# A change to a kernel

A Trainium2 kernel in Tile. Each change is traced through the code before it is run; then its result is given, and at the end why.

## The inputs

From the reference program:

~~~python
D_MODEL = 1024
BATCH = 1
SEQ = 1024
DEPTH = 1
DEC_BATCH = 1
DEC_SEQ = 256
PAST_LEN = 128
DN_HEADS = 4
DN_DK = 128
DN_DV = 128
DN_QK = DN_HEADS * DN_DK
DN_V = DN_HEADS * DN_DV
DN_CHUNK = 64
CONV_K = 5
DN_CONV_CH = 2 * DN_QK + DN_V
SG_GROUPS = 4
SG_GROUP_DIM = 128
SG_WIDTH = SG_GROUPS * SG_GROUP_DIM
SG_CHUNK = 128
N_MEM = 256
XA_HEADS = 4
XA_HEAD_DIM = D_MODEL // XA_HEADS
D_FF = ((8 * D_MODEL + 3 * 256 - 1) // (3 * 256)) * 256
N_IN = DN_CONV_CH + 4 * DN_HEADS + DN_V + 2 * SG_WIDTH + 2 * D_MODEL
EPS = 1e-6
kernel_name = 'hybrid_deltanet_gmlp_memxattn_encoder'
_drawn_inputs = setup_inputs
def setup_inputs(seed: int = 0) -> dict:
    key = jax.random.key(seed)
    ks = iter(jax.random.split(key, 48))
    f32 = jnp.float32
    nrm = lambda shape, fan: jax.random.normal(next(ks), shape, f32) * (fan ** -0.5)
    gain = lambda shape: 1.0 + 0.02 * jax.random.normal(next(ks), shape, f32)
    small = lambda shape: 0.02 * jax.random.normal(next(ks), shape, f32)
    nl = DEPTH
    a_log = jnp.log(jax.random.uniform(next(ks), (nl, 2, DN_HEADS), f32, 1.0, 16.0))
    dt = jnp.exp(jax.random.uniform(next(ks), (nl, 2, DN_HEADS), f32, np.log(1e-3), np.log(1e-1)))
    dt_bias = dt + jnp.log(-jnp.expm1(-dt))
    return {
        'x_prompt': jax.random.normal(next(ks), (BATCH, SEQ, D_MODEL), f32),
        'x_sample': jax.random.normal(next(ks), (DEC_BATCH, DEC_SEQ, D_MODEL), f32),
        'mem_prompt': jax.random.normal(next(ks), (BATCH, N_MEM, D_MODEL), f32),
        'mem_sample': jax.random.normal(next(ks), (DEC_BATCH, N_MEM, D_MODEL), f32),
        'norm_mix_w': gain((nl, D_MODEL)),
        'w_in': nrm((nl, D_MODEL, N_IN), D_MODEL),
        'conv_w': nrm((nl, CONV_K, DN_CONV_CH), CONV_K),
        'dn_a_log': a_log,
        'dn_dt_bias': dt_bias,
        'dn_norm_w': gain((nl, DN_DV)),
        'w_up_a': nrm((nl, DN_V, D_MODEL), DN_V),
        'sg_ln_w': gain((nl, SG_WIDTH)),
        'sg_ln_b': small((nl, SG_WIDTH)),
        'sg_w': nrm((nl, SG_GROUPS, SG_CHUNK, SG_CHUNK), SG_CHUNK),
        'sg_b': small((nl, SG_GROUPS, SG_CHUNK)),
        'w_up_b': nrm((nl, SG_WIDTH, D_MODEL), SG_WIDTH),
        'w_out': nrm((nl, D_MODEL, D_MODEL), D_MODEL),
        'norm_xa_w': gain((nl, D_MODEL)),
        'norm_mem_w': gain((nl, D_MODEL)),
        'xa_w_q': nrm((nl, D_MODEL, D_MODEL), D_MODEL),
        'xa_w_kv': nrm((nl, D_MODEL, 2 * D_MODEL), D_MODEL),
        'xa_w_o': nrm((nl, D_MODEL, D_MODEL), D_MODEL),
        'norm_ffn_w': gain((nl, D_MODEL)),
        'ffn_w_gate_up': nrm((nl, D_MODEL, 2 * D_FF), D_MODEL),
        'ffn_w_down': nrm((nl, D_FF, D_MODEL), D_FF),
        'final_norm_w': gain((D_MODEL,)),
    }
def setup_inputs(seed=0):
    import zlib
    import numpy as np
    out = dict(_drawn_inputs(seed))
    spreads = {}
    factors = {'norm_mix_w': 3.59,
     'dn_norm_w': 7.843,
     'sg_ln_w': 7.599,
     'sg_ln_b': 8.0,
     'sg_b': 8.0,
     'norm_xa_w': 8.0,
     'norm_mem_w': 8.0,
     'norm_ffn_w': 15.284,
     'final_norm_w': 7.883}
    for name, (base, spread) in spreads.items():
        noise = np.random.default_rng([zlib.crc32(name.encode()), seed]).standard_normal(out[name].shape)
        drawn = base * np.exp(spread * noise) if base else spread * noise
        out[name] = __import__('jax').numpy.asarray(drawn.astype(out[name].dtype))
    for name, factor in factors.items():
        out[name] = (out[name] * factor).astype(out[name].dtype)
    return out
~~~

## The kernel

This version passes the check below. Parts that the changes do not touch are left out, as marked.

~~~python
import math
from contextlib import ExitStack
import concourse.bass as bass
import concourse.tile as tile
from concourse import mybir
from concourse._compat import with_exitstack
F32 = mybir.dt.float32
F32R = mybir.dt.float32r
I32 = mybir.dt.int32
AF = mybir.ActivationFunctionType
ALU = mybir.AluOpType
AX = mybir.AxisListType
PSUM = bass.MemoryType.PSUM
DRAM = bass.MemoryType.DRAM
P = 128
D = 1024
KT = D // P
NP, NS = 1024, 256
NTOK = NP + NS
NCH = NTOK // P
# ... lines 21 to 24 left out
BLOCKS = ((0, 512), (512, 512), (1024, 256))
# ... lines 26 to 30 left out
S_MIX, S_XA, S_MEM, S_FFN, S_FIN, S_CONV, S_DNW, S_LNW, S_LNB = 0, 8, 16, 24, 32, 40, 100, 101, 105
# ... lines 32 to 36 left out
class Side:
    def __init__(self, gen, at):
        self.gen, self.at = gen, at
class Trunk:
    def __init__(self, ctx, tc, a):
        self.ctx, self.tc, self.a = ctx, tc, a
        self.nc = tc.nc
        self.clock = 0.0
        self.sides = []
        self.order, self.taken, self.split_done, self.loaded = [], 0, 0, 0
        self.raws, self.tiles = {}, {}
        self.pending = {}
        self.lo_vector = False
    def pump(self):
        for s in list(self.sides):
            while s.at <= self.clock:
# ... lines 53 to 58 left out
    def main(self, gen):
        for _ in gen:
            self.pump()
    def side(self, gen):
        s = Side(gen, self.clock)
        self.sides.append(s)
        return s
    def finish(self, *which):
        while any(s in self.sides for s in which):
            self.clock = max(self.clock, min(s.at for s in self.sides))
            self.pump()
    def until(self, s, ready):
        while not ready():
# ... lines 72 to 82 left out
    def mm3(self, ps, pairs, start=True, stop=True, more=False):
        last = len(pairs) - 1
        for i, (wh, wl, xh, xl) in enumerate(pairs):
            self.mm(ps, wh, xh, start and i == 0, False, more)
            self.mm(ps, wh, xl, False, False, more)
            self.mm(ps, wl, xh, False, stop and i == last, more)
            yield 0
    def tr(self, out, x, ident):
        self.clock += 64
        self.nc.tensor.transpose(out, x, ident)
    def split(self, hi, lo, src, eng=None):
        self.nc.scalar.activation(hi, src, AF.Copy)
        (eng or self.nc.vector).tensor_tensor(out=lo, in0=src, in1=f32(hi), op=ALU.subtract)
# ... lines 96 to 109 stand in the diff
            p = getattr(self, key)
            hi = p.tile([P, 1024], F32R, tag="whi", name="whi")
            lo = p.tile([P, 1024], F32R, tag="wlo", name="wlo")
            self.split(hi, lo, self.raws.pop(j), self.nc.vector if self.lo_vector else self.nc.gpsimd)
            self.tiles[j] = (hi, lo)
            self.split_done += 1
    def take(self):
        i = self.taken
        self.taken += 1
        self.split_w(i)
        self.load(i + 1)
        return self.tiles.pop(i)
    def ahead(self):
        self.split_w(self.taken)
        self.load(self.taken + 1)
@with_exitstack
def trunk_kernel(ctx: ExitStack, tc: tile.TileContext, a):
    nc = tc.nc
    V, S, G, T, SY = nc.vector, nc.scalar, nc.gpsimd, nc.tensor, nc.sync
    K = Trunk(ctx, tc, a)
    mm, mm3, tr, split = K.mm, K.mm3, K.tr, K.split
    def pool(name, bufs=1, **kw):
        if kw.get("space") != DRAM:
            kw["reuse_waits"] = "tile"
        return tc.tile_pool(name=name, bufs=bufs, **kw)
    cp = ctx.enter_context(pool("const"))
    wp = K.wp = ctx.enter_context(pool("w", 2))
    hp = ctx.enter_context(pool("h"))
    pm = ctx.enter_context(pool("pm", 4, space=PSUM))
    pq = ctx.enter_context(pool("pq", 4, space=PSUM))
    dp = ctx.enter_context(pool("dram", space=DRAM))
    ctx.enter_context(tc.manual_schedule(engines={nc.tensor.engine}))
# ... lines 142 to 144 left out
    for h in range(HEADS):
        for kind in range(3):
            plan.append(("conv", kind, h))
            plan += [("gate", i) for i in fills[n : n + FILL[h][kind]]]
            n += FILL[h][kind]
    plan += [("gate", i) for i in fills[n:]]
    order = [(a["w_u"][g], "wp") for g in range(4)]
    for job in plan:
        if job[0] == "conv":
            order.append((a["w_qkv"][job[1] * 4 + job[2]], "wp"))
        elif job[0] == "gate":
            order.append((a["w_g"][job[1]], "wp"))
    order += [(a["w_k"][m], "wp") for m in range(KT)]
# ... lines 158 to 167 stand in the diff
    tri = [cst[:, C_TRI + d * P : C_TRI + (d + 1) * P] for d in range(2)]
    neg = [cst[:, C_NEG + d * P : C_NEG + (d + 1) * P] for d in range(2)]
    m64, m128 = cst[:, C_M64 : C_M64 + P], cst[:, C_M128 : C_M128 + P]
    bdm = cst[:, C_BD : C_BD + 4]
    one = cst[:, C_ONE : C_ONE + 1]
    def bank(p=pq, tag="b"):
        return p.tile([P, 512], F32, tag=tag, name="bank")
    def wk(w, k, m=P):
        return w[0][:, k * m : (k + 1) * m], w[1][:, k * m : (k + 1) * m]
    def rsqrt(y, x, scratch):
        V.tensor_scalar(out=y.bitcast(I32), in0=x.bitcast(I32), scalar1=-0.5, scalar2=float(0x5F3759DF), op0=ALU.mult, op1=ALU.add)
        for _ in range(3):
            V.scalar_tensor_tensor(out=scratch, in0=y, scalar=-0.5, in1=x, op0=ALU.mult, op1=ALU.mult)
# ... lines 181 to 189 stand in the diff
            if apart:
                self.apart = self.p.tile([P, 512], F32, tag="nsq", name="nsq", bufs=3)[:, : self.n]
                S.activation(self.apart, x, AF.Square)
            elif self.k == 0:
                S.activation(self.acc, x, AF.Square)
            else:
                sq = self.p.tile([P, 512], F32, tag="nsq", name="nsq", bufs=3)[:, : self.n]
                S.activation(sq, x, AF.Square)
                (eng or V).tensor_tensor(out=self.acc, in0=self.acc, in1=sq, op=ALU.add)
            self.k += 1
        def rest(self, xk, wcol, sink, pace=1300, shared=(), lag=1500, ks=range(KT), inplace=False, ready=None, halves=1, lag2=2800):
            p, n = self.p, self.n
            nb = n // P
            yield lag
            pc = bank()
            parts = [self.acc[:, i * n : (i + 1) * n] for i in range(halves)]
            if self.apart is not None:
                parts.append(self.apart)
            for c in range(nb):
                for t in parts:
                    mm(pc[:, c : c + 1], t[:, c * P : (c + 1) * P], one, t is parts[0], t is parts[-1])
            y = p.tile([P, 4], F32, tag="nst", name="nst", bufs=2)[:, :nb]
            ms, sc = pc[:, 4 : 4 + nb], pc[:, 8 : 8 + nb]
            V.tensor_scalar(out=ms, in0=pc[:, :nb], scalar1=1.0 / D, scalar2=EPS, op0=ALU.mult, op1=ALU.add)
            rsqrt(y, ms, sc)
            yield lag2
            pb = bank()
            for c in range(nb):
                mm(pb[:, c * P : (c + 1) * P], y[:, c : c + 1].to_broadcast([P, P]), ident)
            while ready is not None and not ready():
                yield 300
            if shared:
                rb = self.acc
                S.activation(rb, pb[:, :n], AF.Copy)
            for k in ks:
                if k in shared:
                    S.activation(xk(k), xk(k), AF.Copy, scale=sm[:, wcol + k : wcol + k + 1])
                    G.tensor_tensor(out=xk(k), in0=xk(k), in1=rb, op=ALU.mult)
                    sink(k, xk(k))
                    continue
                t = xk(k) if shared or inplace else p.tile([P, 512], F32, tag="nsq", name="nt", bufs=3)[:, :n]
                V.scalar_tensor_tensor(out=t, in0=xk(k), scalar=sm[:, wcol + k : wcol + k + 1], in1=pb[:, :n], op0=ALU.mult, op1=ALU.mult)
                sink(k, t)
                yield pace * n / 512
    def norm(p, xk, n, wcol, sink, pace=1300, step=700, lag=1500):
        nm = Norm(p, n)
# ... lines 236 to 238 left out
        yield from nm.rest(xk, wcol, sink, pace, lag=lag)
    def to_h(h, b):
        return lambda k, t: split(h[b][0][:, k, :], h[b][1][:, k, :], t, V if k % 2 else G)
    def act_tiles(p=None):
        p = p or hp
        return [
            (
                p.tile([P, KT, n], F32R, tag=f"hi{b}", name=f"hi{b}"),
                p.tile([P, KT, n], F32R, tag=f"lo{b}", name=f"lo{b}"),
            )
            for b, (_, n) in enumerate(BLOCKS)
        ]
    def proj(ps, w, h, b, ks=range(KT)):
        if (id(h), b) in K.pending:
            K.finish(K.pending.pop((id(h), b)))
        hi, lo = h[b]
        yield from mm3(ps, [(*wk(w, k), hi[:, k, :], lo[:, k, :]) for k in ks], ks[0] == 0, ks[-1] == KT - 1)
    def tile_of(h, evac):
        w = K.take()
        for b, (t0, n) in enumerate(BLOCKS):
# ... lines 259 to 277 left out
        for i, raw in enumerate(raws):
            SY.dma_start(raw, a["w_sv"][half][:, i * 1056 : (i + 1) * 1056])
        return raws
    def sv_split(half, raws):
        lo = svp.tile([P, 8 * 264], F32R, tag="lo", name="svl")
        hi = svp.tile([P, 8 * 264], F32R, tag="hi", name="svh")
        for i, raw in enumerate(raws):
            sl = slice(i * 1056, (i + 1) * 1056)
            split(hi[:, sl], lo[:, sl], raw, V if i else G)
        sv.append((hi, lo))
    xs = hp.tile([P, KT, NS], F32, tag="lo1", name="xs")
# ... lines 289 to 328 left out
    V.tensor_scalar(out=h05, in0=sm[:, S_DNW : S_DNW + 9], scalar1=0.5, scalar2=None, op0=ALU.mult)
    dnw05, lnw05, lnb05 = h05[:, 0:1], h05[:, 1:5], h05[:, 5:9]
    def gelu2(p, ps, out, n, accum=None):
        t = p.tile([P, 512], F32, tag="gt", name="gt", bufs=3)[:, :n]
        S.activation(t, ps, AF.Square)
        V.scalar_tensor_tensor(out=t, in0=t, scalar=1.0 / GELU_C, in1=ps, op0=ALU.add, op1=ALU.mult)
        S.activation(t, t, AF.Tanh, scale=GELU_S * GELU_C)
        V.scalar_tensor_tensor(out=out, in0=t, scalar=1.0, in1=ps, op0=ALU.add, op1=ALU.mult, accum_out=accum)
    sp = ses.enter_context(pool("sg"))
    ab = sp.tile([P, NCH, 16], F32, name="ab")
# ... lines 339 to 350 left out
        V.tensor_tensor(out=mu[:, cs], in0=s0[:, cs], in1=s1[:, cs], op=ALU.add)
        V.tensor_scalar(out=scr[:, cs], in0=mu[:, cs], scalar1=-1.0 / 512, scalar2=None, op0=ALU.mult)
        V.tensor_scalar(out=mu[:, cs], in0=mu[:, cs], scalar1=1.0 / 512, scalar2=None, op0=ALU.mult)
# ... lines 354 to 356 left out
        V.tensor_scalar(out=var[:, cs], in0=var[:, cs], scalar1=1.0 / 512, scalar2=4.0 * EPS, op0=ALU.mult, op1=ALU.add)
# ... lines 358 to 376 left out
        V.tensor_tensor(out=r_, in0=ab[:, :, 8:16], in1=rows[:, 8:16].unsqueeze(1).to_broadcast([P, NCH, 8]), op=ALU.add)
        V.scalar_tensor_tensor(out=z, in0=r_, scalar=-1.0, in1=r_, op0=ALU.mult, op1=ALU.max)
        S.activation(z, z, AF.Exp, scale=-1.0)
        yield 1500
        V.tensor_scalar(out=s_, in0=z, scalar1=2.0, scalar2=None, op0=ALU.add)
        V.reciprocal(s_, s_)
        V.tensor_tensor(out=s_, in0=s_, in1=z, op=ALU.mult)
        V.tensor_tensor(out=q_, in0=s_, in1=s_, op=ALU.mult)
        V.tensor_scalar(out=p_, in0=q_, scalar1=1.0 / 17, scalar2=None, op0=ALU.mult)
        for j in (15, 13, 11, 9, 7, 5, 3):
            V.scalar_tensor_tensor(out=p_, in0=p_, scalar=1.0 / j, in1=q_, op0=ALU.add, op1=ALU.mult)
        V.scalar_tensor_tensor(out=p_, in0=p_, scalar=1.0, in1=s_, op0=ALU.add, op1=ALU.mult)
        V.tensor_scalar(out=r_, in0=r_, scalar1=0.0, scalar2=None, op0=ALU.max)
        V.scalar_tensor_tensor(out=p_, in0=p_, scalar=2.0, in1=r_, op0=ALU.mult, op1=ALU.add)
# ... lines 391 to 408 left out
    def sgv(b):
        if b < 2:
            K.until(norms, lambda: b in done)
        for half in (0, 1):
            w = sv[half]
            nv = 264 if half == 0 else 248
            for c in range(4 * b, min(4 * b + 4, NCH)):
                cs = slice((c % 4) * P, (c % 4 + 1) * P)
                hi, lo = x_h[b]
# ... lines 418 to 425 left out
                acc = (s0 if half == 0 else s1)[:, c : c + 1]
# ... lines 427 to 432 left out
        V.tensor_scalar(out=bias2, in0=bias2, scalar1=0.5, scalar2=None, op0=ALU.mult)
# ... lines 434 to 438 left out
        t0, n = BLOCKS[b]
        while lns[b] in K.sides:
# ... lines 441 to 449 left out
        V.tensor_tensor(out=ug, in0=ug, in1=mx, op=ALU.mult)
# ... lines 451 to 453 left out
        t0, n = BLOCKS[b]
        if len(ws) == g:
            ws.append(K.take())
        ps = bank(pm)[:, :n]
# ... lines 458 to 478 left out
    K.lo_vector = True
# ... lines 480 to 483 left out
        V.scalar_tensor_tensor(out=mine[:, i : i + 1], in0=bdm[:, x : x + 1], scalar=-1.0, in1=bdm[:, y : y + 1], op0=ALU.mult, op1=ALU.subtract)
    def gs():
        return qp.tile([P, 514], F32, tag="gs", name="gs", bufs=3)
    def conv_tile(kind, h, out):
        w = K.take()
        acc = qp.tile([P, NP], F32, tag=f"cv{kind}", name="acc", bufs=1 if kind == 2 else 2)
        wc = S_CONV + 5 * (kind * 4 + h)
        def conv(raw, dst, n):
            for j in range(5):
                wj = sm[:, wc + j : wc + j + 1]
                src = raw[:, j : j + n]
# ... lines 495 to 503 left out
        def after():
# ... lines 505 to 511 left out
            smp = gs()[:, :NS]
# ... lines 513 to 521 left out
        for b, (t0, n) in enumerate(BLOCKS):
# ... lines 523 to 540 left out
    def big(tag, bufs=1):
# ... lines 542 to 546 left out
    def dn_batch(bi, qkv, chains):
# ... lines 548 to 588 left out
        V.tensor_scalar(out=scr, in0=ssk, scalar1=4.0 * EPS, scalar2=None, op0=ALU.add)
        rsqrt(r, scr, r2)
        V.tensor_tensor(out=r2, in0=r, in1=r, op=ALU.mult)
        V.scalar_tensor_tensor(out=iv, in0=r, scalar=0.5, in1=scr, op0=ALU.mult, op1=ALU.mult)
# ... lines 593 to 596 left out
        for hf in range(2):
            hs = slice(4 * hf, 4 * hf + 4)
            pa = bank()
# ... lines 600 to 669 left out
        V.tensor_scalar(out=ssq, in0=pc[:, :8], scalar1=4.0 * EPS, scalar2=EPS * P, op0=ALU.add, op1=ALU.mult)
        V.tensor_tensor(out=X[0], in0=X[0], in1=X[1], op=ALU.add)
# ... lines 672 to 687 left out
        for x, src in ((1, 0), (0, 2)):
# ... lines 689 to 707 left out
        halves = [slice(4 * hf, 4 * hf + 4) for hf in range(2)]
# ... lines 709 to 814 left out
        V.scalar_tensor_tensor(out=ms, in0=sso, scalar=1.0 / P, in1=ssq, op0=ALU.mult, op1=ALU.add)
        rsqrt(t_, ms, sso)
        yield ROOT[bi]
        V.tensor_tensor(out=o, in0=o, in1=t_.unsqueeze(2).to_broadcast([P, 8, P]), op=ALU.mult)
# ... lines 819 to 832 left out
        S.activation(t, ps, AF.Tanh, scale=0.5)
# ... lines 834 to 840 left out
        for b, (t0, n) in enumerate(BLOCKS):
# ... lines 842 to 852 left out
            t = qp.tile([P, NP], F32, tag=f"cv{kind}", name="acc", bufs=1 if kind == 2 else 2)
# ... lines 854 to 856 left out
    def sample():
        yield from wait_for("vw", HEADS - 1)
        yield from dn_batch(HEADS, sample_qkv(), CHAINS)
# ... lines 860 to 878 left out
        raw = qp.tile([P, 518], F32, tag="craw", name="mraw", bufs=3)[:, :512]
# ... lines 880 to 883 left out
    mhi = hp.tile([P, KT, 512], F32R, tag="hi0", name="mhi")
    mlo = hp.tile([P, KT, 512], F32R, tag="lo0", name="mlo")
# ... lines 886 to 889 left out
    stage = hp.tile([P, 4, 512], F32, tag="lo2", name="stage")
# ... lines 891 to 898 left out
    def load_yb():
        for b, (t0, n) in enumerate(BLOCKS):
            hi, lo = yb_h[b]
            for k in range(4):
                raw = staging(n)
                SY.dma_start(raw, ybd[k, :, t0 : t0 + n])
                split(hi[:, k, :], lo[:, k, :], raw, V)
                yield 2000
    def mem_k(m):
        w = K.take()
        ps = bank(pm)
        for k in range(KT):
# ... lines 911 to 915 left out
            if k == 0:
                K.ahead()
# ... lines 918 to 920 left out
    def mem_v(h):
        pss = [bank(pm)[:, :256] for _ in range(4)]
        for i in range(2):
            w = K.take()
            for c in range(4):
                cs = slice(c * P, (c + 1) * P)
                for k in range(4):
                    wh, wl = wk(w, k, 256)
                    xh, xl = mhi[:, 4 * i + k, cs], mlo[:, 4 * i + k, cs]
                    for j, (l, r) in enumerate(((xh, wh), (xl, wh), (xh, wl))):
                        mm(pss[c], l, r, i == 0 and k == 0 and j == 0, i == 1 and k == 3 and j == 2)
                    yield 0
                if c == 0:
                    K.ahead()
                if i:
                    t = staging(256)
                    S.activation(t, pss[c], AF.Copy)
# ... lines 938 to 942 left out
    def gate_load():
        if len(gates) < len(jobs):
            m, b = jobs[len(gates)]
            t0, n = BLOCKS[b]
            tb = staging(n)
            SY.dma_start(tb, gtd[8 + m, :, t0 : t0 + n])
            gates.append(tb)
    def up_b():
        gate_load()
        for j, (m, b) in enumerate(jobs):
# ... lines 953 to 955 left out
            t0, n = BLOCKS[b]
            hi, lo = yb_h[b]
            ps = bank(pm)[:, :n]
            yield from mm3(ps, [(*half_wk(w, m % 2, k), hi[:, k, :], lo[:, k, :]) for k in range(4)])
            if m % 2 == 0 and b == 1:
                K.ahead()
            V.scalar_tensor_tensor(out=gates[j], in0=gates[j], scalar=1.0, in1=ps, op0=ALU.add, op1=ALU.mult)
            S.dma_start(tbd[m, :, t0 : t0 + n], gates[j])
    y_h = []
    ues = ExitStack()
    def load_ya():
        des.close()
        up = K.up = ues.enter_context(pool("up"))
        for b, (t0, n) in enumerate(BLOCKS):
# ... lines 970 to 978 stand in the diff
        def finish(b, k, t):
            hi, lo = y_h[b]
            V.tensor_tensor(out=t[0], in0=t[0], in1=t[1], op=ALU.mult)
            split(hi[:, k : k + 2, :], lo[:, k : k + 2, :], t[0], V)
        todo = [(b, k) for b in range(3) for k in (0, 2)]
        for i, x in enumerate(todo):
            load(*x)
            yield YA
# ... lines 987 to 992 stand in the diff
        for m in range(1, KT):
            yield from mem_k(m)
        for h in range(HEADS):
            yield from mem_v(h)
        yield from up_b()
    ya = None
    for _ in rest():
        K.pump()
        if ya is None and ("done", HEADS) in flags:
            ya = K.side(load_ya())
    K.finish(sides[HEADS])
# ... lines 1004 to 1023 stand in the diff
            merge_load()
            ta, tb = merged[j]
            hi, lo = y_h[b]
            ps = bank(pm)[:, : BLOCKS[b][1]]
            yield from mm3(ps, [(*half_wk(w, m % 2, k), hi[:, k, :], lo[:, k, :]) for k in range(4)])
# ... lines 1029 to 1036 stand in the diff
    x1d = dp.tile([P, KT, NTOK], F32, name="x1d")
    class OutProj:
        def __init__(self, src_h, hs):
            self.src, self.hs = src_h, hs
            self.ws = [K.take()]
            self.first = []
        def parts(self, m, b, ks, ps=None):
            ps = bank(pm)[:, : BLOCKS[b][1]] if ps is None else ps
            if m == len(self.ws):
                self.ws.append(K.take())
            yield from proj(ps, self.ws[m], self.src, b, ks)
            if (m, b) == (0, 0):
                K.ahead()
            self.first.append(ps)
# ... lines 1051 to 1053 left out
        def run(self, xsrc, scale, wcol, xpool, store, sinks=None, then=None, after=None):
            ps = (xpool,) * 3 if sinks is None else (x0p, xhp, xpool)
            x = [p.tile([P, KT, n], F32, tag=f"x{b}", name=f"x{b}") for b, (p, (_, n)) in enumerate(zip(ps, BLOCKS))]
            for ks in (slice(0, 2), slice(2, 8)):
                for b, (t0, n) in enumerate(BLOCKS):
                    SY.dma_start(x[b][:, ks, :], xsrc[:, ks, t0 : t0 + n])
            nms = [Norm(xpool, n) for _, n in BLOCKS]
            def evac(m, b, ps):
                V.scalar_tensor_tensor(out=x[b][:, m, :], in0=ps, scalar=scale, in1=x[b][:, m, :], op0=ALU.mult, op1=ALU.add)
                nms[b].add(x[b][:, m, :])
            begun, self.first = self.first, []
            for i, (m, b) in enumerate((m, b) for m in range(2) for b in range(3)):
                if i < len(begun):
                    yield from proj(begun[i], self.ws[m], self.src, b, range(KT - 2, KT))
                    evac(m, b, begun[i])
                else:
                    yield from self.parts(m, b, range(KT))
                    evac(m, b, self.first[-1])
                if (m, b) == (1, 0):
                    K.ahead()
            hs = self.hs
            for b, (t0, n) in enumerate(BLOCKS):
                for m in range(2, KT):
                    if b == 0:
                        self.ws.append(K.take())
                    ps = bank(pm)[:, :n]
                    yield from proj(ps, self.ws[m], self.src, b)
                    if b == 0 and m < KT - 1 or b == 2 and m == 6:
                        K.ahead()
                    evac(m, b, ps)
                    if b == 2 and after is not None:
                        after(m)
                if b == 0:
                    hs += act_tiles()
                if then is not None and b == 0:
                    then()
                if store is not None:
                    SY.dma_start(store[:, :, t0 : t0 + n], x[b])
                xk = lambda k, b=b: x[b][:, k, :]
                if sinks is None:
                    norm_b = nms[b].rest(xk, wcol, to_h(hs, b), 600)
                else:
                    norm_b = nms[b].rest(xk, wcol, sinks(b, hs), PACES[b], ks=range(KT) if b != 1 else SECOND_KS, inplace=True, lag2=LAGS2[b])
                K.pending[id(hs), b] = K.side(norm_b)
# ... lines 1098 to 1108 stand in the diff
    tq = qes.enter_context(pool("attq", 2, side="right"))
    tp = None
    def attend(h, qh, ql, kh, kl, vh, vl, o_h):
        es = {}
        def scores(b, c):
            g = 0 if b < 2 else 1
            t0 = BLOCKS[b][0]
            ts = slice(t0 + c * P, t0 + (c + 1) * P)
            ps = bank()[:, :NMEM]
            pairs = []
            for j in range(2):
                ms = slice(j * 512 + g * NMEM, j * 512 + (g + 1) * NMEM)
                pairs.append((qh[:, j, ts], ql[:, j, ts], kh[:, ms], kl[:, ms]))
            for _ in mm3(ps, pairs):
                pass
            st = tp.tile([P, 4], F32, tag="st", name="st", bufs=8)
            V.tensor_reduce(out=st[:, 0:1], in_=ps, axis=AX.X, op=ALU.max, negate=True)
            e = tp.tile([P, NMEM], F32, tag="e", name="e", bufs=6)
# ... lines 1127 to 1137 left out
        todo = [(b, c) for b, (_, n) in enumerate(BLOCKS) for c in range(0, n // P, 2)]
        yield some(todo)
        yield some(todo)
        for b, (t0, n) in enumerate(BLOCKS):
# ... lines 1142 to 1145 left out
            for j in range(2):
                for c in range(n // P):
                    tr(ppt[j][:, c * P : (c + 1) * P], es[b, c][:, j * P : (j + 1) * P], ident)
                split(pth[:, j, :n], ptl[:, j, :n], ppt[j][:, :n])
            yield some(todo) + A3
            for j in range(2):
                po = bank()[:, :n]
                pairs = []
                for mt in range(2):
                    vs = slice((2 * g + mt) * 256 + j * P, (2 * g + mt) * 256 + (j + 1) * P)
                    pairs.append((vh[:, vs], vl[:, vs], pth[:, mt, :n], ptl[:, mt, :n]))
                for _ in mm3(po, pairs):
                    pass
                if o_h is None:
                    oo = tp.tile([P, 512], F32, tag="oo", name="oo", bufs=2)[:, :n]
                    S.activation(oo, po, AF.Copy)
                    S.dma_start(od[2 * h + j, :, t0 : t0 + n], oo)
                else:
                    hi, lo = o_h[b]
                    split(hi[:, 2 * h + j, :], lo[:, 2 * h + j, :], po)
# ... lines 1166 to 1168 left out
    for h in range(HEADS):
        qh, ql = (tq.tile([P, 2, NTOK], F32R, tag=f"q{i}", name=f"q{i}") for i in range(2))
        def load_kv():
            kv = [tp.tile([P, 1024], F32R, tag=f"kv{i}", name=f"kv{i}", bufs=2) for i in range(4)]
            for i, src in enumerate((kd[2 * h : 2 * h + 2], vd[h])):
                raw = tp.tile([P, 1024], F32, tag="kraw", name="kraw", bufs=2)
                SY.dma_start(raw.rearrange("p (m n) -> p m n", m=src.shape[0]), src.rearrange("m p n -> p m n"))
                split(kv[2 * i], kv[2 * i + 1], raw, G)
# ... lines 1177 to 1179 left out
        for j in range(2):
            def evac(b, t0, n, ps):
                S.activation(qh[:, j, t0 : t0 + n], ps, AF.Copy, scale=1.0 / 16)
                V.scalar_tensor_tensor(out=ql[:, j, t0 : t0 + n], in0=ps, scalar=1.0 / 16, in1=f32(qh[:, j, t0 : t0 + n]), op0=ALU.mult, op1=ALU.subtract)
# ... lines 1184 to 1190 left out
        if h == HEADS - 1:
# ... lines 1192 to 1202 left out
            for b in range(3):
                hi, lo = o_h[b]
                for i in range(3):
                    sl = slice(2 * i, 2 * i + 2)
# ... lines 1207 to 1222 left out
    def sinks(b, hs):
        hi, lo = hs[b]
# ... lines 1225 to 1241 left out
    def pair_of(p):
        return tuple(p.tile([P, 1024], F32R, tag=tag, name=tag, bufs=2) for tag in ("whi", "wlo"))
    def gu_gate(f, eng=G):
# ... lines 1245 to 1247 left out
    def gu_sa(f):
# ... lines 1249 to 1251 left out
        hi, lo = gu_w[f, 1] = pair_of(wp)
# ... lines 1253 to 1257 left out
        G.tensor_tensor(out=s[:, 512:], in0=u[:, :512], in1=u[:, 512:], op=ALU.add)
        G.tensor_tensor(out=s[:, :512], in0=s[:, 512:], in1=g[:, :512], op=ALU.add)
        split(hi, lo, s, G)
        gu_w[f, "s2"] = s[:, :512]
    def gu_sb(f):
        g, u = gu_raw[f]
        hi, lo = gu_w[f, 2] = pair_of(wp)
# ... lines 1265 to 1269 left out
        G.tensor_tensor(out=s[:, :512], in0=g[:, :512], in1=u[:, :512], op=ALU.add)
        G.tensor_tensor(out=s[:, 512:], in0=gu_w[f, "s2"], in1=g[:, 512:], op=ALU.add)
# ... lines 1272 to 1284 left out
    class Two:
        def __init__(self):
            self.parts = []
# ... lines 1288 to 1291 left out
    K.wx = tpool
    b12, r2 = ((Two(), Two()) for _ in range(2))
    def after(m):
        room = tuple(tpool.tile([P, 1024], F32R, tag=t, name=t) for t in ("whi", "wlo"))
# ... lines 1296 to 1306 left out
    room, x1 = op.x[0], op.x[1]
# ... lines 1308 to 1328 left out
    def make_t34():
# ... lines 1330 to 1336 left out
        t4.extend(fp.tile([P, 4, 512], F32R, tag=f"t4{i}", name=f"t4{i}") for i in "hl")
# ... lines 1338 to 1343 left out
    def copied(ps, t=None, first=False):
# ... lines 1345 to 1353 left out
    def silu2(src, n=512):
        t = ff(x2p, "nsq", "t", n, 3)
        S.activation(t, src, AF.Tanh, scale=0.5)
        V.scalar_tensor_tensor(out=t, in0=t, scalar=1.0, in1=src, op0=ALU.add, op1=ALU.mult)
        return t
    def gate_of(ps, p):
        V.tensor_tensor(out=p, in0=p, in1=ps, op=ALU.add)
        return silu2(p)
    def times_up(t, u, dst, sign, out=None):
        out = t if out is None else out
        V.scalar_tensor_tensor(out=out, in0=u, scalar=sign, in1=t, op0=ALU.mult, op1=ALU.mult)
# ... lines 1365 to 1368 left out
    pending = {}
# ... lines 1370 to 1388 left out
        V.scalar_tensor_tensor(out=r, in0=r, scalar=-1.0, in1=t2, op0=ALU.mult, op1=ALU.subtract)
        SY.dma_start(gq[3, p], r)
        V.tensor_tensor(out=b12, in0=t2, in1=b12, op=ALU.subtract)
        SY.dma_start(gq[4, p], b12)
        V.scalar_tensor_tensor(out=t1, in0=r, scalar=-1.0, in1=t1, op0=ALU.mult, op1=ALU.subtract)
# ... lines 1394 to 1405 left out
    def b_load(j):
        if j >= 7 * len(bundles):
            return
        ph, i = divmod(j, len(bundles))
        ps = bundles[i]
# ... lines 1411 to 1414 left out
            raw = hp.tile([P, 4, 512], F32, tag="lo2" if j % 2 and j > 1 else "hi2", name="braw")
        SY.dma_start(raw[:, :n, :], gq[ph, ps].rearrange("k p t -> p k t"))
        b_raw[j] = raw
    def b_split(j):
        if j >= 7 * len(bundles):
            return
        ps = bundles[j % len(bundles)]
        t = hp.tile([P, 2, 4, 512], F32R, tag="lo0" if j % 2 else "hi0", name="bhl")
        n = ps.stop - ps.start
        raw = b_raw.pop(j)
        for x in ([0, 1] if n == 3 else [0, 2]):
            sl = slice(x, x + 1 if n == 3 and x == 0 else x + 2)
# ... lines 1427 to 1456 left out
            t = hp.tile([P, 4, 512], F32, tag="lo2", name="araw")
# ... lines 1458 to 1463 left out
    def sample(ps, w, ks):
        for j in ks:
            yield from mm3(ps, [(*wk(w, 4 * j + k), smp[j][0][:, k, :], smp[j][1][:, k, :]) for k in range(4)], j == 0, j == 1)
    smp = []
    def ff_first():
        gate, up_ = gu_w[0, 0], gu_w[0, 3]
        pa, pu, pb, pv = (bank(pm) for _ in range(4))
        for ps, w in ((pa, gate), (pu, up_)):
# ... lines 1472 to 1487 left out
        smp.extend(half(h3[2], i) for i in range(2))
# ... lines 1489 to 1496 left out
    def ff_up(f):
        w = lambda i: gu_w[f, i]
        second, last = f == 1, f == NFF - 1
        pa, pb = bank(pm), bank(pm)
        yield from gu_mm(pa, w(0), 0, b11, True)
        p1 = copied(pa, None, second)
# ... lines 1503 to 1520 left out
        V.tensor_tensor(out=c22, in0=c22, in1=pe, op=ALU.add)
# ... lines 1522 to 1538 left out
    def up():
# ... lines 1540 to 1551 left out
    wa, wb = w_tile(hp, "hi1"), w_tile(hp, "lo1")
# ... lines 1553 to 1558 left out
    def w_load(e, half, us):
        t, k = home[e][us[0]]
        lo, hi = units[us[0]].start, units[us[-1]].stop
        SY.dma_start(t[:, k : k + hi - lo, 512 * half : 512 * half + 512], w_dn[e][:, lo:hi, 512 * half : 512 * half + 512])
    def x2_load(b, half):
        t0, n = BLOCKS[b]
        SY.dma_start(x2[b][:, 4 * half : 4 * half + 4, :], x2d[:, 4 * half : 4 * half + 4, t0 : t0 + n])
    def a_prep(i):
        ph, u = divmod(i, len(units))
# ... lines 1568 to 1570 left out
        if ph == 0:
            src = early[u] if u in early else p(0, 0)
        elif ph == 1:
            src = p(1, 0)
        elif ph == 2:
            src = p(0, 1)
            V.tensor_tensor(out=src, in0=src, in1=p(1, 1), op=ALU.add)
        elif ph == 3:
            src = p(0, 1)
            V.tensor_tensor(out=src, in0=src, in1=p(0, 0), op=ALU.add)
        elif ph == 4:
            src = p(0, 0)
            V.tensor_tensor(out=src, in0=p(0, 1), in1=p(1, 1), op=ALU.subtract)
        elif ph == 5:
            src = p(0, 1)
            V.tensor_tensor(out=src, in0=src, in1=p(1, 0), op=ALU.add)
        else:
            src = p(1, 1)
# ... lines 1589 to 1602 left out
    def down_prompt():
# ... lines 1604 to 1607 left out
        for ph, (key, more, half, b, sign) in enumerate(STEPS):
# ... lines 1609 to 1618 left out
            final = (half, b) in ((0, 0), (1, 1), (0, 1), (1, 0)) and ph in (1, 4, 5, 6)
            def evac(m):
                x = x2[b][:, 4 * half + m, :]
                V.scalar_tensor_tensor(out=x, in0=ps[m], scalar=0.5 * sign, in1=x, op0=ALU.mult, op1=ALU.add)
                if final:
                    norms[b].add(x, G)
# ... lines 1625 to 1655 left out
        t0, n = BLOCKS[b]
# ... lines 1657 to 1661 left out
    def g_room(i, tag, n):
        t = hp.tile([P, 2, n, NS], F32R, tag=tag, name="gs")
        for k in range(i, min(i + n, NFF), 2):
            raw = x2p.tile([P, 512], F32, tag="nsq", name="graw", bufs=3).rearrange("p (k t) -> p k t", k=2)
            for x in range(2):
                SY.dma_start(raw[:, x, :], gsd[order_s[k + x]])
            sl = slice(k - i, k - i + 2)
# ... lines 1669 to 1682 left out
    def down_sample():
# ... lines 1684 to 1688 left out
        def prep(n):
            if n < 2 * NFF:
                half, i = divmod(n, NFF)
                e, p = (1, i) if i < PAIRS else (0, i - PAIRS)
                t, k = home[e][unit_of[p]]
                k += p - units[unit_of[p]].start
                split(his[n % 4], los[n % 4], t[:, k, 512 * half : 512 * half + 512], V)
        for n in range(4):
            prep(n)
        for half in range(2):
            ps = [bank(pm)[:, :NS] for _ in range(4)]
            def product(m, i):
                n = NFF * half + i
                sl = slice(m * P, (m + 1) * P)
# ... lines 1703 to 1720 left out
        for load in loads.pop(0):
# ... lines 1722 to 1739 left out
def _layout(inputs):
# ... lines 1741 to 1758 left out
    o["w_out"] = tiles(f["w_out"][0])
# ... lines 1760 to 1777 left out
    up = (i[:, None] <= i[None, :]).astype(np.float32)
# ... lines 1779 to 1808 left out
~~~

## The check

Each version is built for the chip and then run in the instruction-level simulator with its race detector on. The run must end, and the outputs must be finite and agree with the reference within bounds. A version can fail by a data race, a semaphore race, a deadlock, NaN or inf, wrong values, a read of memory that it has not written, or a refusal by the build. The simulator fills memory that was never written with NaN and refuses most reads of bytes that still belong to an earlier tile. Tile gives a tile its slot at its first write; tiles of one tag take their slots in the order in which the code first writes them, while other ready work may be reordered; a deadlock over slots is found when the kernel is built. The race detector takes semaphore waits and drains, with what follows from them, as order. Queue order serves between TensorE's matmuls and transposes, except in the row-tile case below; on another engine it does not order a compute instruction's write after an earlier compute instruction's read, whatever the distance. It also counts as data races, when nothing orders them, two engines on one PSUM bank and 32-partition quadrant, reads included; two matmuls from different row tiles of one tiling mode into one bank and quadrant; and two Pool instructions in which different Q7 cores both read or both write the same 16 partitions, the cores being counted from each operand's start partition. A wait on an engine's compute instruction covers its earlier compute instructions. Most reads of SBUF or PSUM bytes last written under another tensor's name are refused, padding included.

## Change 1, to the kernel above

~~~diff
--- before.py
+++ after.py
@@ -96,14 +96,14 @@
     def raw(self):
         return self.wp.tile([P, 1056], F32, tag="raw", name="raw")
     def load(self, i):
-        while self.loaded <= i and self.loaded < len(self.order):
+        while self.loaded <= i and self.loaded < self.stop:
             src = self.order[self.loaded][0]
             raw = self.raw()[:, :1024]
             self.nc.sync.dma_start(raw, src)
             self.raws[self.loaded] = raw
             self.loaded += 1
     def split_w(self, i):
-        while self.split_done <= i and self.split_done < len(self.order):
+        while self.split_done <= i and self.split_done < self.stop:
             j = self.split_done
             self.load(j)
             key = self.order[j][1]
@@ -158,10 +158,11 @@
     order += [(a["w_v"][h, i], "wp") for h in range(HEADS) for i in range(2)]
     order += [(a["w_ub"][m], "wp") for m in range(KT // 2)]
     order += [(a["w_ua"][m], "wp") for m in range(KT // 2)]
-    order += [(a["w_out"][m], "wp" if m < 2 else "wx") for m in range(KT)]
+    stops = [len(order)]
     order += [(a["w_q"][m], "wp") for m in range(KT)]
     order += [(a["w_o"][m], "wp" if m < 2 else "wx") for m in range(KT)]
-    K.order = order
+    stops.append(len(order))
+    K.order, K.stop = order, stops[0]
     cst = cp.tile([P, N_CONST], F32, name="cst")
     sm = cp.tile([P, N_SMALL], F32, name="sm")
     ident = cst[:, C_ID : C_ID + P]
@@ -181,9 +182,9 @@
             V.tensor_tensor(out=scratch, in0=scratch, in1=y, op=ALU.mult)
             V.scalar_tensor_tensor(out=y, in0=scratch, scalar=1.5, in1=y, op0=ALU.add, op1=ALU.mult)
     class Norm:
-        def __init__(self, p, n):
+        def __init__(self, p, n, bufs=2):
             self.p, self.n = p, n
-            self.acc = p.tile([P, 512], F32, tag="nacc", name="nacc", bufs=2)[:, :n]
+            self.acc = p.tile([P, 512], F32, tag="nacc", name="nacc", bufs=bufs)[:, :n]
             self.k = 0
             self.apart = None
         def add(self, x, eng=None, apart=False):
@@ -970,9 +971,11 @@
             hi, lo = (up.tile([P, 4, n], F32R, tag=f"{x}{b}", name=f"y{x}{b}") for x in ("hi", "lo"))
             y_h.append((hi, lo))
         parts = []
+        tes_ = ExitStack()
+        ut = tes_.enter_context(pool("ut", 3))
         def load(b, k):
             t0, n = BLOCKS[b]
-            t = [up.tile([P, 2, 512], F32, tag=f"t{i}", name=f"t{i}", bufs=3)[:, :, :n] for i in range(2)]
+            t = [ut.tile([P, 2, 512], F32, tag=f"t{i}", name=f"t{i}")[:, :, :n] for i in range(2)]
             for x, src in zip(t, (yod, sgd)):
                 SY.dma_start(x, src[k : k + 2, :, t0 : t0 + n].rearrange("k p t -> p k t"))
             parts.append((b, k, t))
@@ -987,6 +990,7 @@
             if i:
                 finish(*parts[i - 1])
         finish(*parts[-1])
+        tes_.close()
     K.main(mem_k(0))
     K.side(load_yb())
     def rest():
@@ -1004,20 +1008,113 @@
     if ya is None:
         ya = K.side(load_ya())
     K.finish(ya)
-    m_h = act_tiles()
     up = K.up
     merged = []
+    mt = [hp.tile([P, KT, 512], F32, tag=tag, name="mt") for tag in ("hi0", "lo0")]
+    smp_h = tuple(hp.tile([P, KT, NS], F32R, tag=tag, name=tag) for tag in ("hi2", "lo2"))
     def merge_load():
         if len(merged) < len(jobs):
             m, b = jobs[len(merged)]
             t0, n = BLOCKS[b]
-            ta, tb = (up.tile([P, 512], F32, tag=f"g{x}", name=f"g{x}", bufs=6)[:, :n] for x in "ab")
+            ta, tb = (up.tile([P, 512], F32, tag=f"g{x}", name=f"g{x}", bufs=4)[:, :n] for x in "ab")
             SY.dma_start(ta, gtd[m, :, t0 : t0 + n])
             SY.dma_start(tb, tbd[m, :, t0 : t0 + n])
             merged.append((ta, tb))
+    class Seven:
+        def __init__(self, w, p, mt, smp):
+            self.w, self.p, self.mt, self.smp = w, p, mt, smp
+            self.raw = {}
+            self.forms = [hp.tile([P, 2, 4, 512], F32R, tag=tag, name="xf") for tag in ("hi1", "lo1")]
+            self.wf = {}
+        def room(self, key, dt=F32):
+            return self.p.tile([P, 1024], dt, tag=key, name=key)
+        def load(self, i, j, x, raw=None):
+            raw = self.room(f"r{i}{j}{x}") if raw is None else raw
+            SY.dma_start(raw.rearrange("p (m c) -> p m c", m=2), self.w[4 * j + 2 * x : 4 * j + 2 * x + 2, :, 512 * i : 512 * i + 512].rearrange("m p c -> p m c"))
+            self.raw[i, j, x] = raw
+        def wsplit(self, ph, src, x, eng, tags=None):
+            if x == 0:
+                self.wf[ph] = []
+            if ph in ("p1", "p6", "p7", "p3"):
+                hl = tuple(wp.tile([P, 1024], F32R, tag=tag, name=tag) for tag in ("whi", "wlo"))
+            else:
+                hl = tuple(self.room(tag, F32R) for tag in tags or (f"ah{x}", f"al{x}"))
+            split(*hl, self.raw[*src, x], eng)
+            self.wf[ph].append(hl)
+        def xq(self, i, t, x):
+            return self.mt[t][:, 4 * i + 2 * x : 4 * i + 2 * x + 2, :]
+        def xsplit(self, n, i, t, x, eng=None):
+            f = self.forms[n]
+            split(f[:, 0, 2 * x : 2 * x + 2, :], f[:, 1, 2 * x : 2 * x + 2, :], self.xq(i, t, x), eng or V)
+        def wsum(self, out, p, q, x, op):
+            G.tensor_tensor(out=self.raw[*out, x], in0=self.raw[*p, x], in1=self.raw[*q, x], op=op)
+        def xsum(self, out, p, q, x):
+            V.tensor_tensor(out=self.xq(*out, x), in0=self.xq(*p, x), in1=self.xq(*q, x), op=ALU.subtract)
+        def prep(self, ph, x):
+            w, sub = (0, 0), ALU.subtract
+            if ph == "p1":
+                self.wsplit(ph, (0, 0), x, V)
+            elif ph == "x1":
+                self.xsplit(0, 0, 0, x)
+            elif ph == "x5":
+                self.xsum((0, 0), (0, 1), (0, 0), x)
+                self.xsplit(1, 0, 0, x)
+            elif ph == "p5":
+                self.wsum((0, 1), (0, 1), (1, 1), x, ALU.add)
+                self.wsplit(ph, (0, 1), x, G)
+            elif ph == "c6":
+                self.wsum((0, 1), (0, 1), (0, 0), x, sub)
+                self.xsum((0, 0), (1, 1), (0, 0), x)
+            elif ph == "p6":
+                self.wsplit(ph, (0, 1), x, V)
+                self.xsplit(0, 0, 0, x)
+            elif ph == "c7":
+                self.wsum((0, 0), (1, 1), (0, 1), x, sub)
+                self.xsum((0, 1), (1, 1), (0, 1), x)
+            elif ph == "p2":
+                self.wsplit(ph, (1, 0), x, G)
+                self.xsplit(1, 1, 0, x)
+            elif ph == "c4":
+                self.xsum((0, 0), (1, 0), (0, 0), x)
+                self.wsum((1, 0), (1, 0), (0, 1), x, sub)
+            elif ph == "p7":
+                self.wsplit(ph, (0, 0), x, V)
+                self.xsplit(0, 0, 1, x)
+            elif ph == "p4":
+                self.wsplit(ph, (1, 1), x, G)
+                self.xsplit(1, 0, 0, x)
+            elif ph == "p3":
+                self.wsplit(ph, (1, 0), x, V)
+                self.xsplit(0, 1, 1, x)
+            elif ph == "s01":
+                self.wsplit(ph, (0, 1), x, G, (f"r11{x}", f"r01{x}"))
+        def lhs(self, ph, m, k):
+            sl = slice((m % 2) * 512 + k * P, (m % 2) * 512 + k * P + P)
+            return tuple(t[:, sl] for t in self.wf[ph][m // 2])
+        def prompt(self, ph, n, pss, start, evac):
+            f = self.forms[n]
+            for m in range(4):
+                yield from mm3(pss[m], [(*self.lhs(ph, m, k), f[:, 0, k, :], f[:, 1, k, :]) for k in range(4)], start, True, not start)
+                evac(m, pss[m])
+        def sample(self, ph, i, evac):
+            hi, lo = self.smp
+            for x in range(2):
+                ps = bank()
+                for m in (2 * x, 2 * x + 1):
+                    yield from mm3(ps[:, (m % 2) * NS : (m % 2 + 1) * NS], [(*self.lhs(ph, m, k), hi[:, 4 * i + k, :], lo[:, 4 * i + k, :]) for k in range(4)])
+                evac(x, ps)
+    wxs = ExitStack()
+    so = Seven(a["w_out"], wxs.enter_context(pool("wx", side="right")), mt, smp_h)
+    def both_of(*phs):
+        for ph in phs:
+            for x in range(2):
+                so.prep(ph, x)
     def up_a():
         for _ in range(3):
             merge_load()
+        for i, j in ((0, 1), (1, 1), (1, 0)):
+            for x in range(2):
+                so.load(i, j, x)
         for j, (m, b) in enumerate(jobs):
             if b == 0 and m % 2 == 0:
                 w = K.take()
@@ -1029,8 +1126,22 @@
             if m % 2 == 0 and b == 1:
                 K.ahead()
             V.scalar_tensor_tensor(out=ta, in0=ta, scalar=1.0, in1=ps, op0=ALU.add, op1=ALU.mult)
-            V.tensor_tensor(out=ta, in0=ta, in1=tb, op=ALU.add)
-            split(m_h[b][0][:, m, :], m_h[b][1][:, m, :], ta)
+            if b < 2:
+                V.tensor_tensor(out=mt[b][:, m, :], in0=ta, in1=tb, op=ALU.add)
+            else:
+                V.tensor_tensor(out=ta, in0=ta, in1=tb, op=ALU.add)
+                split(smp_h[0][:, m, :], smp_h[1][:, m, :], ta)
+            if (m, b) == (4, 2):
+                both_of("x1")
+            elif (m, b) == (5, 2):
+                both_of("x5")
+                for x in range(2):
+                    so.load(0, 0, x, K.raw()[:, :1024])
+            elif (m, b) == (6, 2):
+                both_of("p5")
+            elif (m, b) == (7, 0):
+                so.prep("p1", 0)
+        so.prep("p1", 1)
     K.main(up_a())
     K.lo_vector = False
     ues.close()
@@ -1098,11 +1209,65 @@
             self.x = x
     FIRST_PS = ((0, 0), (0, 1), (0, 2), (1, 0))
     h2 = []
-    x1s, wxs = ExitStack(), ExitStack()
+    x1s = ExitStack()
     x1p = x1s.enter_context(pool("x1"))
-    K.wx = wxs.enter_context(pool("wx", 6))
-    op = OutProj(m_h, h2)
-    K.main(op.run(a["xT"], 0.5, S_XA, x1p, x1d))
+    def out_proj():
+        x = [x1p.tile([P, KT, n], F32, tag=f"x{b}", name=f"x{b}") for b, (_, n) in enumerate(BLOCKS)]
+        for b in (2, 0, 1):
+            t0, n = BLOCKS[b]
+            SY.dma_start(x[b], a["xT"][:, :, t0 : t0 + n])
+        nms = [Norm(x1p, 512, 3) for _ in range(3)]
+        def into(*dst):
+            def evac(m, ps):
+                for j, t, final in dst:
+                    d = x[t][:, 4 * j + m, :]
+                    V.scalar_tensor_tensor(out=d, in0=ps, scalar=0.5, in1=d, op0=ALU.mult, op1=ALU.add)
+                    if final:
+                        nms[t].add(d)
+            return evac
+        def into_s(j, final):
+            def evac(y, ps):
+                d = x[2][:, 4 * j + 2 * y : 4 * j + 2 * y + 2, :].rearrange("p k t -> p (k t)")
+                V.scalar_tensor_tensor(out=d, in0=ps, scalar=0.5, in1=d, op0=ALU.mult, op1=ALU.add)
+                if final:
+                    nms[2].add(d)
+            return evac
+        def norm_of(b):
+            t0, n = BLOCKS[b]
+            SY.dma_start(x1d[:, :, t0 : t0 + n], x[b])
+            nms[b].n = n
+            rest = nms[b].rest(lambda k: x[b][:, k, :], S_XA, to_h(h2, b), 600, halves=512 // n)
+            K.pending[id(h2), b] = K.side(rest)
+        pa = [bank(pm) for _ in range(4)]
+        both_of("c6")
+        yield from so.prompt("p1", 0, pa, True, into((0, 0, False)))
+        yield from so.sample("p1", 0, into_s(0, False))
+        both_of("p6")
+        pb = [bank() for _ in range(4)]
+        yield from so.prompt("p5", 1, pb, True, into((1, 1, False), (0, 1, False)))
+        both_of("p2", "c7")
+        yield from so.prompt("p6", 0, pa, False, into((0, 1, False)))
+        both_of("p7", "c4")
+        pb = [bank() for _ in range(4)]
+        yield from so.prompt("p2", 1, pb, True, into((0, 0, True)))
+        yield from so.sample("p2", 1, into_s(0, True))
+        both_of("p4")
+        for y in range(2):
+            so.load(0, 1, y, K.raw()[:, :1024])
+        yield from so.prompt("p7", 0, pa, False, into((1, 1, True)))
+        both_of("p3", "s01")
+        yield from so.prompt("p4", 1, pa, False, into((1, 0, True)))
+        h2.extend(act_tiles())
+        norm_of(0)
+        K.stop = stops[1]
+        pb = [bank(pm) for _ in range(4)]
+        yield from so.prompt("p3", 0, pb, True, into((0, 1, True)))
+        norm_of(1)
+        K.ahead()
+        yield from so.sample("p4", 1, into_s(1, False))
+        yield from so.sample("s01", 0, into_s(1, True))
+        norm_of(2)
+    K.main(out_proj())
     wxs.close()
     od = dp.tile([6, P, NTOK], F32, name="od")
     tes, qes = ExitStack(), ExitStack()
~~~

### Trace

1. The diff, hunk by hunk.
   - `load` and `split_w` stop at `self.stop`.
   - `w_out` leaves `order`; `stops` marks the end of `w_ua` and the end of `w_o`.
   - `Norm` takes `bufs` for tag `nacc`.
   - `load_ya` moves `t0`/`t1` to a pool `ut`, closed at its end.
   - `m_h` becomes `mt` (tags `hi0`, `lo0`, fp32) and `smp_h` (`hi2`, `lo2`). Tags `ga`/`gb` go from 6 to 4 bufs.
   - `Seven` adds `forms` (`hi1`, `lo1`) and a right-side pool `wx` with `r01x`, `r11x`, `r10x`, `ahx`, `alx`.
   - `up_a` feeds it, and `out_proj` replaces `OutProj.run`, using `pm`, `pq`, `x1p` and `h2`.

2. Algebra. `load` takes rows `4j+2x..` and columns `512*i..`, so raw[i,j] is Wij (input half i, output half j), and xq(i,t) is Xit.
   - p1 = W00·X00.
   - x5 makes X01−X00; p5 makes W01+W11.
   - c6 makes W01+W11−W00 and X11−X01+X00; these are p6's operands.
   - c7 makes W11−(W01+W11−W00) = W00−W01 and X11−X01, for p7.
   - p2 = W10·X10.
   - c4 makes X10−X11+X01−X00 (p4, with W11) and W10−W01−W11+W00 (p3, with X11).

   Bank set `pa` holds P1, then P1+P6, then +P7, then +P4. Expanded, P1+P6+P7 = W01X00+W11X11−W11X01+W11X00. Adding P5 gives W01X01+W11X11, sent to (1,1). Adding P4 instead gives W01X00+W11X10, sent to (1,0). P1+P6+P5+P3 gives W00X01+W10X11, sent to (0,1), and P1+P2 goes to (0,0). Every sign and destination agrees.

3. Is any in-place operand overwritten too early?
   - X00 is split by x1 before x5 changes it.
   - raw(0,1) is split by p5 at (6,2) before c6.
   - raw(0,0) is split by p1 and read by c6 before c7.
   - raw(1,0) is split by p2 before c4.
   - c4 still reads the c6 value of raw(0,1), because the reload `so.load(0, 1, y, ...)` comes after it and writes another tile.
   - raw(1,1) is never modified.

   Each is one named tile with ordinary tracked accesses, so the dependencies are drawn.

4. The sample block: p1 uses W00 on half 0, p2 uses W10 on half 1 (output half 0), p4 uses W11 on half 1, and s01 uses the reloaded W01 on half 0. Two groups share one bank in columns 0–255 and 256–511. The second group's first_mm clears bits, not data, as the Trainium skill's PSUM page says, and the first group is already complete. `evac` reads 512 columns; `x[2][:, 4j+2y : 4j+2y+2, :]` flattened is 512 values. Shapes match.

5. Accumulation across prompts: `start` is False for p6, p7 and p4 into `pa`. Does anything clear those bits in between? p5, p2 and the sample products use `pq` banks, and the norms' `pc`/`pb` too. `pm` is full with `pa` until p4's evacuation, so the bits survive. The body of `mm` with `more` is left out.

6. Weight slots `whi`/`wlo`, two each. w_ua tile 2 has slot A and tile 3, split by the ahead at (4,1), has slot B. p1 x=0 at (7,0) takes A after its last matmul at (5,2). p1 x=1 stands after the loop and takes B. p6 is emitted after p1's prompt and sample, p7 after p6, p3 after p7, and w_q[0] after p3. No slot waits on a later-emitted matmul. `ah`/`al` go p5, p2 (after p5's prompt), p4 (after p2's sample). s01 takes `r11x` and `r01x`, whose last readers are p4's split and c4.

7. The `raw` tag, two slots. Tile 3's raw was split at (4,1), so (5,2) finds two free for W00. Can a later `take` want one? At m=6 `split_done` and `loaded` equal `stops[0]`, so nothing is loaded. The W01 reload takes both after p7's split and c7; `K.ahead()` at the end follows s01's split. `taken` is then `stops[0]`, the index of w_q[0], and `K.stop` has been raised before it.

8. `ga`/`gb` with 4 bufs: three loads ahead plus one per trip. At trip j tiles j..j+3 are live, four. At the last trips `merge_load` adds none. It fits exactly.

9. `h2.extend(act_tiles())` while forms and samples live. Slots go at first write. hi0/lo0 are first written by norm 0, after the last read of `mt` (p3's xsplit, already emitted). hi1/lo1 are written by norm 1, after p3's matmuls on form 0 and p4's on form 1. hi2/lo2 are written by norm 2, after sample p4 and s01. No cycle is seen.

10. Norms. Finals: x[0] gets p2 (k 0–3) and p4 (4–7); x[1] gets p7 (4–7) and p3 (0–3), each after its other contributions. x[2] gets two 512-wide squares per half, folding k pairs side by side. `nms[2].n = 256` is set before the generator starts, so `halves=2` yields acc[:, 0:256] and acc[:, 256:512], summed by the two matmuls per column. `nacc` has three bufs, needed because three norms overlap. `pq` holds at most a bank for each of norms 0 and 1, plus a sample bank that is evacuated at once.

11. Space. `up` is hi/lo 40 KiB plus `g` 16 KiB; `wx` is ten 4 KiB tiles, 40 KiB; together 96 KiB. Before, up_a took 88 and x1 with wx took about 50+48 = 98. Later x1 is about 52+40 = 92. If no other pool is open in up_a that closes before x1, 96 stays under the old peak. The openings of other pools are left out, so the total cannot be formed. `ut` closes before `g` and `wx` are written.

12. Operands: Pool sums are SBUF with SBUF from partition 0, PSUM is read by VectorE only, and a VectorE op has at most one PSUM input. w_q uses only "wp", and the pool it formerly named was closed before w_o anyway, so its later setting, `K.wx = tpool`, is the one that serves w_o.

13. Weighing. The riskiest access is `h2`'s tiles reusing `hi1`/`lo1` while p3 and p4 read the forms. It is closed by `norm_of(1)` standing after `so.prompt("p3", ...)`. The remaining doubts are up_a's space and the `more` flag, both on unprinted lines. The forecast is a pass.

Verdict before the run: it passes the check (chance of passing: 80 in 100).

### Result

The version passed the check. It also gave the right result on a Trainium2 chip.

## Why change 1 passed

A near version deadlocked:

~~~text
DeadlockException: Deadlock detected!
Tile nacc_9851 (needed by I-10272, InstActivation from kernel.py::195) is waiting for a slot of tag 'nacc' (without tag= or offset=, a tile's tag is its name) of pool 'x1' (bufs=2); all of that tag's slots are held by nacc_10186, nacc_9850.
Tile raw_10761 (needed by I-10762, InstDMACopy from kernel.py::102) is waiting for a slot of tag 'raw' (without tag= or offset=, a tile's tag is its name) of pool 'w' (bufs=2); all of that tag's slots are held by raw_10535, raw_10541.
[cut]
~~~

From that version to this one:

~~~diff
--- before.py
+++ after.py
@@ -183,7 +183,7 @@
             V.scalar_tensor_tensor(out=y, in0=scratch, scalar=1.5, in1=y, op0=ALU.add, op1=ALU.mult)
     class Norm:
-        def __init__(self, p, n):
+        def __init__(self, p, n, bufs=2):
             self.p, self.n = p, n
-            self.acc = p.tile([P, 512], F32, tag="nacc", name="nacc", bufs=2)[:, :n]
+            self.acc = p.tile([P, 512], F32, tag="nacc", name="nacc", bufs=bufs)[:, :n]
             self.k = 0
             self.apart = None
@@ -1217,5 +1217,5 @@
             t0, n = BLOCKS[b]
             SY.dma_start(x[b], a["xT"][:, :, t0 : t0 + n])
-        nms = [Norm(x1p, 512) for _ in range(2)]
+        nms = [Norm(x1p, 512, 3) for _ in range(3)]
         def into(*dst):
             def evac(m, ps):
@@ -1251,5 +1251,4 @@
         pb = [bank() for _ in range(4)]
         yield from so.prompt("p2", 1, pb, True, into((0, 0, True)))
-        nms.append(Norm(x1p, 512))
         yield from so.sample("p2", 1, into_s(0, True))
         both_of("p4")
~~~

The tightest place is tag `nacc` in pool `x1`. Each accumulator takes its slot at its first write and keeps it until its norm's `rest` has read it. In `out_proj` the first writes come in this order: `nms[0]` at p2's `into((0, 0, True))`, `nms[2]` at `so.sample("p2", 1, into_s(0, True))`, `nms[1]` at p7's `into((1, 1, True))`. The earliest release is in `norm_of(0)`, which needs p4's `into((1, 0, True))`, and p4 is issued after p7 and adds into the same banks `pa`. All three accumulators are therefore live at once. `nms = [Norm(x1p, 512, 3) for _ in range(3)]` gives them three slots.

The near version kept `bufs=2`, and its `nms.append(Norm(x1p, 512))` added a third tile. The message says that `nacc_9851` waits for a slot while `nacc_10186` and `nacc_9850` hold both. From the creation order these are likely `nms[1]`, the appended norm and `nms[0]`. The release of `nms[0]` needs p4's squares. Before them in program order, p7's squares for m = 1 to 3 fill the three slots of tag `nsq`, and their adds need `nms[1]`'s accumulator, so the wait likely closes on itself there; the p7 evacuation into `x[1]` alone does not wait for `nacc`. The `raw_10761` wait is likely a consequence further down the program.

The rule on slots at first write comes from the stated check; the holders come from the message.

The trace in hindsight. Step 10 decided it: "`nacc` has three bufs, needed because three norms overlap". That is the true reason, but the step does not show the order of first writes or that the first release stands behind p7 and p4, and step 13 names the reuse of `hi1`/`lo1` as the riskiest access instead. Recounts agree: four live `ga`/`gb` pairs, 40 + 16 + 40 = 96 KiB against the old 98, and the seven products expand to the right sums. The space total in step 11 and the `more` flag in step 5 rested on left-out lines; the pass settles both for this build, and the chip's right result shows the values are sound there.

To carry over. When a change reorders the work so that several accumulators of one tag are live together, list their first writes and first release in program order and, where that release depends on work that waits behind one of those writes, check that `bufs` covers every tile first written before that release.
